# A change to a kernel

A Trainium2 kernel in Tile for eight cores. Each change is traced through the code before it is run; then its result is given, and at the end why.

## The inputs

From the reference program:

~~~python
D_MODEL = 1024
BATCH = 1
SEQ = 512
DEPTH = 1
CHUNK = 64
Q_BLOCK = 128
MEM_LEN = 256
HEAD_DIM = 64
BR_W = 512
N_BRANCH = 4
A_HEADS = BR_W // (2 * HEAD_DIM)
F_HEADS = BR_W // HEAD_DIM
CONV_W = BR_W
CONV_K = 31
SC_W = BR_W
SC_K = 3
IN_COLS = 3 * BR_W + (3 * BR_W + F_HEADS) + 2 * CONV_W + 3 * SC_W
X_HEADS = 4
X_HEAD_DIM = 128
X_W = X_HEADS * X_HEAD_DIM
D_FF = 2816
FFN_K = 3
EPS = 1e-6
kernel_name = "hybrid_parallel_gated_streaming_encoder"
_drawn_inputs = setup_float32
def setup_float32(seed: int = 0) -> dict:
    key = jax.random.key(0)
    ks = iter(jax.random.split(key, 48))
    L, D = DEPTH, D_MODEL
    def nrm(shape, scale):
        return jax.random.normal(next(ks), shape, jnp.float32) * scale
    def gain(shape):
        return 1.0 + nrm(shape, 0.05)
    return {
        "x": nrm((BATCH, SEQ, D), 1.0),
        "mem": nrm((BATCH, MEM_LEN, D), 1.0),
        "norm_mix_pre": gain((L, D)),
        "norm_mix_post": gain((L, D)),
        "w_in": nrm((L, D, IN_COLS), D ** -0.5),
        "b_fgt": 2.0 + nrm((L, F_HEADS), 0.1),
        "lam_q1": nrm((L, HEAD_DIM), 0.1),
        "lam_k1": nrm((L, HEAD_DIM), 0.1),
        "lam_q2": nrm((L, HEAD_DIM), 0.1),
        "lam_k2": nrm((L, HEAD_DIM), 0.1),
        "diff_norm": gain((L, 2 * HEAD_DIM)),
        "b_glu": nrm((L, 2 * CONV_W), 0.02),
        "conv_dw": nrm((L, CONV_K, CONV_W), CONV_K ** -0.5),
        "conv_dw_b": nrm((L, CONV_W), 0.02),
        "conv_ln_g": gain((L, CONV_W)),
        "conv_ln_b": nrm((L, CONV_W), 0.02),
        "sc_w": nrm((L, SC_K, SC_W), SC_K ** -0.5),
        "w_branch": nrm((L, N_BRANCH, BR_W, D), BR_W ** -0.5),
        "w_gate": nrm((L, D, N_BRANCH * D), D ** -0.5),
        "b_gate": nrm((L, N_BRANCH * D), 0.02),
        "w_out": nrm((L, D, D), D ** -0.5),
        "norm_x_pre": gain((L, D)),
        "norm_x_post": gain((L, D)),
        "norm_mem": gain((L, D)),
        "w_xq": nrm((L, D, X_W), D ** -0.5),
        "w_xkv": nrm((L, D, 2 * X_W), D ** -0.5),
        "w_xo": nrm((L, X_W, D), X_W ** -0.5),
        "norm_ffn_pre": gain((L, D)),
        "norm_ffn_post": gain((L, D)),
        "w_up": nrm((L, D, 2 * D_FF), D ** -0.5),
        "ffn_dw": nrm((L, FFN_K, 2 * D_FF), FFN_K ** -0.5),
        "ffn_dw_b": nrm((L, 2 * D_FF), 0.02),
        "w_down": nrm((L, D_FF, D), D_FF ** -0.5),
    }
def setup_float32(seed=0):
    import zlib
    import numpy as np
    out = dict(_drawn_inputs(seed))
    spreads = {}
    factors = {'b_fgt': 40.664,
     'lam_q1': 200.0,
     'lam_k2': 200.0,
     'b_glu': 7.569,
     'conv_dw_b': 4.499,
     'conv_ln_g': 2.99,
     'conv_ln_b': 8.0,
     'b_gate': 8.0,
     'ffn_dw_b': 4.171,
     'diff_norm': 3.879,
     'lam_k1': 8.0}
    for name, (base, spread) in spreads.items():
        noise = np.random.default_rng([zlib.crc32(name.encode()), seed]).standard_normal(out[name].shape)
        drawn = base * np.exp(spread * noise) if base else spread * noise
        out[name] = __import__('jax').numpy.asarray(drawn.astype(out[name].dtype))
    for name, factor in factors.items():
        out[name] = (out[name] * factor).astype(out[name].dtype)
    return out
def setup_inputs():
    return {k: jnp.asarray(v).astype(jnp.bfloat16) for k, v in setup_float32(0).items()}
~~~

## The kernel

This version passes the check below. Parts that the changes do not touch are left out, as marked.

~~~python
from concourse import mybir
import concourse.bass as bass
BF = mybir.dt.bfloat16
F32 = mybir.dt.float32
A = mybir.AluOpType
ACTF = mybir.ActivationFunctionType
AX = mybir.AxisListType
G = [list(range(8))]
EPS = 1e-6
SH = ("core_a", "core_b", "hbm")
def input_shard_spec():
    return {
# ... lines 13 to 21 left out
def kernel(tc, ins, outs):
    nc = tc.nc
    V, S, P, T, SY = nc.vector, nc.scalar, nc.gpsimd, nc.tensor, nc.sync
    out = outs[0]
    x, mem = ins["x"][0], ins["mem"][0]
    w_in, w_gate, w_up = ins["w_in"][0], ins["w_gate"][0], ins["w_up"][0]
# ... lines 28 to 33 left out
    def after(i, j):
        tc.add_manual_dep(i.ins, j.ins.name, dep_sync, reason="pace")
    def order(i, j):
        tc.add_manual_dep(i.ins, j.ins.name, dep_order, reason="order")
# ... lines 38 to 47 left out
                return i
            return call
    V, S, T = Pinned(nc.vector), Pinned(nc.scalar), Pinned(nc.tensor)
    from contextlib import ExitStack
    with ExitStack() as es:
        C = es.enter_context(tc.sbuf_pool(name="c", bufs=1))
# ... lines 54 to 61 stand in the diff
            return PM.tile(list(shape), dt, tag="mm", name="mm")
        def sc_(shape=(128, 512), dt=F32):
            return PA.tile(list(shape), dt, tag="sc", name="sc")
        def tp(shape=(128, 1024), dt=BF):
            return PT.tile(list(shape), dt, tag="tp", name="tp")
        def sm(shape=(128, 512), dt=F32):
            return PS.tile(list(shape), dt, tag="sm", name="sm")
        warm = C.tile([128, 512], BF, name="warm")
        V.memset(warm[:], 0.0)
        ident = C.tile([128, 128], BF, name="ident")
        P.memset(ident[:], 1.0)
        P.affine_select(out=ident[:], in_=ident[:], pattern=[[-1, 128]], compare_op=A.is_equal, fill=0.0, base=0, channel_multiplier=1)
        epsc = C.tile([128, 1], F32, name="epsc")
        V.memset(epsc[:], EPS)
        prow = C.tile([64, 128], BF, name="prow")
        V.memset(prow[:], 0.0)
# ... lines 78 to 80 left out
        csall = K.tile([128, 8, 2, 256], BF, name="csall")
# ... lines 82 to 87 left out
        cc = es.enter_context(tc.collective(
            replica_groups=G, sems=10,
            shared_outs=[stall[:], csall[:], afall[:], xkvall[:], mixT[:], hfall[:], rsb[:], finall[:]]))
        def send(sem, dst, src, acq, **kw):
            inc = cc.remote_dma_broadcast_einops(dst, src, remote_sem=cc.sems[sem], **kw)
            t = cc.last_trigger
# ... lines 94 to 99 stand in the diff
        w_in_r = w_in.rearrange("(k p) c -> p k c", p=128)
        base = (spid // 4) * 1536 + (spid % 4) * 128
        def load_qkv(i):
            SY.dma_start(out=wqkv[:, :, i * 128:(i + 1) * 128], in_=w_in_r[:, :, bass.ds(base + i * 512, 128)])
        load_qkv(2)
        SY.dma_start(out=wqkv[:, :, 384:386], in_=w_in_r[:, :, bass.ds((spid % 4) * 2 + 3072, 2)])
# ... lines 106 to 108 left out
        SY.dma_start(out=bft[:], in_=ins["b_fgt"][:, bass.ds((spid % 4) * 2, 2)].to_broadcast([128, 2]))
        crow = C.tile([48, 64], BF, name="crow")
        SY.dma_start(out=crow[32:34, :], in_=ins["b_glu"][0].rearrange("(u c) -> u c", u=2)[:, bass.ds(spid * 64, 64)])
        wcs = W.tile([128, 8, 5, 64], BF, name="wcs")
        def load_cs(i):
            SY.dma_start(out=wcs[:, :, i, :], in_=w_in_r[:, :, bass.ds(spid * 64 + (3080 + i * 512), 64)])
        load_cs(0)
        load_cs(1)
        SY.dma_start(out=prow[32:36, :], in_=ins["b_gate"][0].rearrange("(n c) -> n c", n=4)[:, bass.ds(spid * 128, 128)])
        for i in range(2, 5):
            load_cs(i)
        wg = W.tile([128, 8, 4, 128], BF, name="wg", tag="w2")
        wg_r = w_gate.rearrange("(k p) c -> p k c", p=128)
        pace = []
        for n in range(4):
            pace.append(SY.dma_start(out=wg[:, :, n, :], in_=wg_r[:, :, bass.ds(spid * 128 + n * 1024, 128)]))
# ... lines 125 to 127 left out
        pace.append(SY.dma_start(out=wxkv[:], in_=ins["w_xkv"][0].rearrange("(k p) c -> p k c", p=128)))
        wbr = ins["w_branch"][0]
# ... lines 130 to 135 left out
        bup = ins["ffn_dw"][0]
        bub = ins["ffn_dw_b"][0]
        for gv in range(2):
            for kt in range(3):
                w = 128 if kt < 2 else 96
                SY.dma_start(out=prow2[gv * 9 + kt * 3: gv * 9 + kt * 3 + 3, 0:w],
# ... lines 142 to 149 stand in the diff
        P.affine_select(out=mask2[:, 1, :], in_=mask2[:, 1, :], pattern=[[-1, 128]], compare_op=A.is_ge, fill=-1e30, base=0, channel_multiplier=1)
        vm2 = C.tile([128, 2, 2, 128], BF, name="vm2")
        P.memset(vm2[:], 1.0)
        P.memset(vm2[:, 1, 0, 64:128], 0.0)
        P.memset(vm2[:, 1, 1, 0:64], 0.0)
        ftab = C.tile([128, 2], F32, name="ftab")
        P.memset(ftab[:, 0:1], 0.0)
        P.memset(ftab[:, 1:2], 1.0)
        tri = C.tile([128, 512], F16, name="tri")
        P.memset(tri[:], 1.0)
        P.affine_select(out=tri[:, 0:128], in_=tri[:, 0:128], pattern=[[1, 128]], compare_op=A.is_ge, fill=0.0, base=0, channel_multiplier=-1)
        mhalf = C.tile([128, 4], F32, name="mhalf")
        P.memset(mhalf[:], -0.5)
        onef = C.tile([1, 128], F32, name="onef")
        P.memset(onef[:], 1.0)
        ones1k = C.tile([128, 128], F32, name="ones1k")
        P.memset(ones1k[:], 1.0 / 1024)
        P.dma_start(out=crow[0:31, :], in_=ins["conv_dw"][0])
        P.dma_start(out=crow[31:32, :], in_=ins["conv_dw_b"][:])
        P.dma_start(out=crow[34:35, :], in_=ins["conv_ln_g"][:])
        P.dma_start(out=crow[35:36, :], in_=ins["conv_ln_b"][:])
        P.dma_start(out=crow[36:39, :], in_=ins["sc_w"][0])
        lamt = C.tile([1, 4, 64], BF, name="lamt")
        for i, n in enumerate(("lam_q1", "lam_k1", "lam_q2", "lam_k2")):
            P.dma_start(out=lamt[:, i, :], in_=ins[n][:])
        P.dma_start(out=prow[36:37, :], in_=ins["diff_norm"][:])
        P.dma_start(out=prow[8:16, :], in_=ins["norm_mem"][0].rearrange("(k p) -> k p", p=128))
        P.dma_start(out=prow[16:24, :], in_=ins["norm_x_pre"][0].rearrange("(k p) -> k p", p=128))
        P.dma_start(out=prow[24:32, :], in_=ins["norm_ffn_pre"][0].rearrange("(k p) -> k p", p=128))
        identf = C.tile([128, 128], F32, name="identf")
        V.tensor_copy(identf[:], ident[:])
        pairs = C.tile([128, 64], F32, name="pairs")
        V.tensor_tensor(pairs[:], identf[:, 0:64], identf[:, 64:128], A.add)
        pair = C.tile([128, 2, 64], F32, name="pair")
        V.tensor_scalar(pair[:], pairs[:].unsqueeze(1).to_broadcast([128, 2, 64]), 1.0 / 1024, None, A.mult)
        s16 = C.tile([128, 16], F32, name="s16")
        V.tensor_reduce(s16[:], identf[:].rearrange("p (r j) -> p j r", j=16), AX.X, A.add)
# ... lines 187 to 190 left out
        pw = mm()
# ... lines 192 to 195 left out
        hT = W.tile([128, 8, 512], BF, name="hT", tag="w4")
        xn = K.tile([128, 4, 1024], BF, name="xn", tag="b1")
# ... lines 198 to 202 left out
        gmix = C.tile([128, 8], F32, name="gmix")
        def rstd(dst, src, **kw):
            S.activation(dst, src, ACTF.Ln, bias=epsc[:], **kw)
            return S.activation(dst, dst, ACTF.Exp, scale=-0.5)
        def tt(t):
            return slice(t * 128, (t + 1) * 128)
        def square(t):
            sqj = R.tile([128, 1024], BF, name="sqj", tag="st%d" % (t % 2))
            if t % 2 == 0:
                S.activation(sqj[:], xs[:, t, :], ACTF.Square, accum_out=ss[:, t:t + 1])
            else:
                V.tensor_tensor_reduce(sqj[:], xs[:, t, :], xs[:, t, :], 1.0, 0.0, A.mult, A.add, ss[:, t:t + 1])
        def scale(t):
            rstd(rs[:, t:t + 1], ss[:, t:t + 1], scale=1.0 / 1024)
        def xnorm(t):
# ... lines 218 to 236 stand in the diff
            V.tensor_copy(fg[:, 2 * b:2 * b + 2, :], pvs[b][:, :, 128:130])
        def vevict(b):
            V.tensor_tensor(v0[:, 2 * b:2 * b + 2, :], pvs[b][:, :, 0:128], vm[:, 0:1, :].to_broadcast([128, 2, 128]), A.mult)
            V.tensor_tensor(v1[:, 2 * b:2 * b + 2, :], pvs[b][:, :, 0:128], vm[:, 1:2, :].to_broadcast([128, 2, 128]), A.mult)
        pqk = [sc_(), sc_()]
        def qk(i, t0, t1):
            cols = slice(t0 * 128, t1 * 128)
            for k in range(8):
                T.matmul(pqk[i][:, cols], lhsT=wqkv[:, k, i * 128:(i + 1) * 128], rhs=hT[:, k, cols], start=(k == 0), stop=(k == 7),
                         skip_group_check=True)
        square(0)
        square(1)
        scale(0)
# ... lines 250 to 293 stand in the diff
        V.scalar_tensor_tensor(fa[:], f1[:], -1.0, f1[:], A.mult, A.max)
        fe = C.tile([128, 4, 2], F32, name="fe")
        S.activation(fe[:], fa[:], ACTF.Exp, scale=-1.0)
        fl = C.tile([128, 4, 2], F32, name="fl")
        lnop = S.activation(fl[:], fe[:], ACTF.Ln, bias=1.0)
        V.tensor_scalar(f1[:], f1[:], 0.0, None, A.min)
# ... lines 300 to 333 stand in the diff
            for c in range(2):
                T.matmul(sc[c][:, L - 128:L], lhsT=ident[:], rhs=mask[:], start=False, stop=True, skip_group_check=True)
        def a_exp(i):
            L = 128 * (i + 1)
            rst[i] = rsum = R.tile([128, 2], F32, name="rsum")
            nmx = R.tile([128, 2], F32, name="nmx")
            pet[i] = pe = R.tile([128, 2, 512], BF, name="pe")
            for c in range(2):
                st = R.tile([128, 512], F32, name="st%d" % c)
                V.tensor_tensor_reduce(st[:, 0:L], sct[i][c][:, 0:L], cb[:, c, 0:L], -0.125, 3e38, A.add, A.min, nmx[:, c:c + 1])
                S.activation(pe[:, c, 0:L], st[:, 0:L], ACTF.Exp, bias=nmx[:, c:c + 1], scale=-1.0, accum_out=rsum[:, c:c + 1])
        ptst = {}
        def a_turn(i):
            for c in range(2):
                ptp = tp([128, 4, 128])
                for j in range(i + 1):
                    T.transpose(ptp[:, j, :], pet[i][:, c, j * 128:(j + 1) * 128], ident[:])
                ptst[i, c] = pts = R.tile([128, 4, 128], BF, name="pts%d" % c)
                if c == 0:
                    V.tensor_copy(pts[:, 0:i + 1, :], ptp[:, 0:i + 1, :])
                else:
                    S.copy(pts[:, 0:i + 1, :], ptp[:, 0:i + 1, :])
        def a_values(i):
            avt[i] = av = sm([128, 2, 128])
            for c in range(2):
                vv = (v0, v1)[c]
                for j in range(i + 1):
                    T.matmul(av[:, c, :], lhsT=ptst[i, c][:, j, :], rhs=vv[:, j, :], start=(j == 0), stop=(j == i))
        def a_norm(i):
            rsum, av = rst[i], avt[i]
            V.reciprocal(rsum[:], rsum[:])
            V.tensor_tensor(rsum[:, 1:2], rsum[:, 1:2], coef[:], A.mult)
            ya = R.tile([128, 128], F32, name="ya")
            V.tensor_scalar(ya[:], av[:, 0, :], rsum[:, 0:1], None, A.mult)
            V.scalar_tensor_tensor(ya[:], av[:, 1, :], rsum[:, 1:2], ya[:], A.mult, A.add)
# ... lines 369 to 429 stand in the diff
        P.memset(u2[64:128, 0:29], 0.0)
        P.memset(u2[64:128, 541:542], 0.0)
        V.scalar_tensor_tensor(u2[0:64, 30:286], psg[0:64, 0, :], ccol[0:64, 32:33], glu[0:64, :], A.add, A.mult)
# ... lines 433 to 514 stand in the diff
        var = C.tile([128, 4], F32, name="var")
        V.tensor_tensor(var[:], stt[:, 0], stt[:, 0], A.mult)
        V.tensor_tensor(var[:], stt[:, 1], var[:], A.subtract)
        V.tensor_scalar(var[:], var[:], 0.0, EPS, A.max, A.add)
# ... lines 519 to 527 stand in the diff
        pyn = tp([128, 2, 128])
        for b in range(4):
            h = b // 2
            T.transpose(pyn[h * 64:(h + 1) * 64, b % 2, :], yn[:, b, :], ident[:], tile_position=(0, h * 64))
        dd = K.tile([128, 256], BF, name="dd")
        V.tensor_scalar(dd[:], pyn[:].rearrange("p a t -> p (a t)"), chalf[:, 34:35], chalf[:, 35:36], A.mult, A.add)
        tc_ = K.tile([128, 256], BF, name="tc_")
        ctanh = S.activation(tc_[:], dd[:], ACTF.Tanh)
# ... lines 536 to 543 stand in the diff
        for k in range(4):
            pace.append(SY.dma_start(out=wo[:, 2 * k:2 * k + 2, :], in_=wo_r[:, 2 * k:2 * k + 2, :]))
        xo_ = K.tile([128, 512], BF, name="xo_")
        for h in range(2):
            SY.dma_start(out=xo_[h * 64:(h + 1) * 64, :], in_=x[bass.ds(spid * 64, 64), h * 512:(h + 1) * 512])
        gb = {}
        for n in ("norm_mix_post", "norm_x_post", "norm_ffn_post"):
            gb[n] = C.tile([128, 512], BF, name="g_" + n)
            for h in range(2):
                SY.dma_start(out=gb[n][h * 64:(h + 1) * 64, :], in_=ins[n][:, h * 512:(h + 1) * 512].to_broadcast([64, 512]))
        wxq = W.tile([128, 8, 512], BF, name="wxq", tag="w2")
        wxq_r = ins["w_xq"][0].rearrange("(k p) c -> p k c", p=128)
# ... lines 556 to 558 left out
        wxo_r = ins["w_xo"][0].rearrange("(k p) c -> p k c", p=128)
# ... lines 560 to 563 left out
        for gv in range(2):
            for k in range(2):
                pace.append(SY.dma_start(out=wu[:, 4 * k:4 * k + 4, gv, :], in_=wu_r[:, 4 * k:4 * k + 4, bass.ds(spid * 352 + gv * 2816, 352)]))
        wd = W.tile([128, 3, 1024], BF, name="wd", tag="w1")
        wdn = ins["w_down"][0]
        pace.append(SY.dma_start(out=wd[:, 0:2, :], in_=wdn[0:256].rearrange("(k p) c -> p k c", p=128)))
        pace.append(SY.dma_start(out=wd[0:96, 2, :], in_=wdn[256:352]))
        for a, b in zip(pace, pace[2:]):
            after(b, a)
        S.activation(C.tile([128, 1], F32, name="dln")[:], epsc[:], ACTF.Ln)
        mix = K.tile([128, 512], BF, name="mix")
        prods = [R.tile([128, 512], BF, name="prc%d" % n, tag=t) for n, t in enumerate(("pe", "pe", "pts0", "pts0"))]
        def br_cs(n):
            ps = mm()
            for k in range(8):
                T.matmul(ps[:], lhsT=wbcs[n * 64:(n + 1) * 64, k, :], rhs=csall[n * 64:(n + 1) * 64, k].rearrange("p h t -> p (h t)"),
                         start=(k == 0), stop=(k == 7))
            V.tensor_tensor(prods[2 + n][:], gate[:, 2 + n, :], ps[:], A.mult)
        def br_af(n):
            ps = sc_()
            for k in range(4):
                T.matmul(ps[:], lhsT=wb[:, n, k, :], rhs=afall[:, n * 4 + k, :], start=(k == 0), stop=(k == 3))
            V.tensor_tensor(prods[n][:], gate[:, n, :], ps[:], A.mult)
        br_cs(1)
        br_af(0)
        V.tensor_tensor(prods[3][:], prods[3][:], prods[0][:], A.add)
        br_af(1)
        V.tensor_tensor(prods[3][:], prods[3][:], prods[1][:], A.add)
        br_cs(0)
        V.tensor_tensor(mix[:], prods[3][:], prods[2][:], A.add)
        t_mix = send(5, mixT[:], mix[:], mixT[:], rearrange="R p (S t) -> S p R t")
        mss = C.tile([128, 2], F32, name="mss")
        mT = K.tile([128, 8, 256], BF, name="mT")
        for t in range(2):
            sqj = R.tile([128, 1024], BF, name="sqj", tag="st%d" % (t % 2))
            S.activation(sqj[:], ms[:, t, :], ACTF.Square, accum_out=mss[:, t:t + 1])
            V.tensor_scalar(mss[:, t:t + 1], mss[:, t:t + 1], 1.0 / 1024, EPS, A.mult, A.add)
            P.tensor_tensor(mss[:, t:t + 1], mss[:, t:t + 1], mhalf[:, 0:1], A.pow)
            V.tensor_scalar(ms[:, t, :], ms[:, t, :], mss[:, t:t + 1], None, A.mult)
            pt = tp([128, 8, 128])
            for k in range(8):
                T.transpose(pt[:, k, :], ms[:, t, k * 128:(k + 1) * 128], ident[:])
            V.tensor_tensor(mT[:, :, t * 128:(t + 1) * 128], pt[:], pcol[:, 8:16].unsqueeze(2).to_broadcast([128, 8, 128]), A.mult)
        px = sm([128, 256])
# ... lines 608 to 610 left out
        S.copy(xkvm[:], px[:])
        send(4, xkvall[:], xkvm[:], xkvall[:], repeat="R p f -> S p R f")
        xv = K.tile([128, 2, 512], BF, name="xv")
        for mb in range(2):
            pt = tp([128, 4, 128])
            for h in range(4):
                T.transpose(pt[:, h, :], xkvall[:, 4 + h, mb * 128:(mb + 1) * 128], ident[:])
# ... lines 618 to 634 left out
        def post_norm(py, g, res, nm, full=True):
# ... lines 636 to 643 left out
            V.scalar_tensor_tensor(xf[:], yg[:], r1[:], res[:], A.mult, A.add)
            return xb, xf
        def gain_T(xb, c0, nm):
            pt = tp([128, 4, 2, 64])
            for j in range(4):
                T.transpose(pt[:, j].rearrange("p h t -> p (h t)"), xb[:, j * 128:(j + 1) * 128], ident[:])
            xT = K.tile([128, 2, 4, 64], BF, name="xT" + nm)
            V.tensor_tensor(xT[:].rearrange("p h j t -> p j h t"), pt[:],
                            pcol[:, c0:c0 + 8].rearrange("p (h j) -> p j h", h=2).unsqueeze(3).to_broadcast([128, 4, 2, 64]), A.mult)
            return xT
        py = mm()
        for k in range(8):
            for h in range(2):
                T.matmul(py[h * 64:(h + 1) * 64, :], lhsT=mixT[:, k, :], rhs=wo[:, k, h * 512:(h + 1) * 512],
                         start=(k == 0), stop=(k == 7), tile_position=(0, h * 64))
# ... lines 659 to 661 left out
        pq = mm([128, 4, 64])
# ... lines 663 to 667 left out
        psx2 = mm([128, 2, 256])
        for hp in range(2):
            for e in range(2):
                T.matmul(psx2[e * 64:(e + 1) * 64, hp, :], lhsT=xq[:, hp * 2 + e, :], rhs=xkvall[:, hp * 2 + e, :],
                         start=True, stop=True, tile_position=(0, e * 64))
        xnm = C.tile([128, 2], F32, name="xnm")
        V.tensor_reduce(xnm[:], psx2[:], AX.X, A.max, negate=True)
# ... lines 675 to 677 left out
        for hp in range(2):
            S.activation(xp[:, hp, :], psx2[:, hp, :], ACTF.Exp, bias=xnm[:, hp:hp + 1], scale=r2[:], accum_out=xsum[:, hp:hp + 1])
        V.reciprocal(xsum[:], xsum[:])
        ptx = tp([128, 2, 2, 128])
        for hp in range(2):
            V.tensor_scalar(xp[:, hp, :], xp[:, hp, :], xsum[:, hp:hp + 1], None, A.mult)
            for mb in range(2):
                T.transpose(ptx[:, hp, mb, :], xp[:, hp, mb * 128:(mb + 1) * 128], ident[:])
        xpT = K.tile([128, 2, 2, 128], BF, name="xpT")
        V.tensor_copy(xpT[:], ptx[:])
        pox = mm([128, 4, 64])
# ... lines 689 to 693 left out
        S.copy(oxT[:], pox[:])
        pxo = mm()
        for k in range(4):
            for h in range(2):
                T.matmul(pxo[h * 64:(h + 1) * 64, :], lhsT=oxT[:, k, :], rhs=wxo[:, k, h * 512:(h + 1) * 512],
                         start=(k == 0), stop=(k == 3), tile_position=(0, h * 64))
# ... lines 700 to 703 left out
        V.tensor_scalar(sd[:], pairs[:], s1[:], None, A.mult)
        prb = sm([128, 64])
# ... lines 706 to 709 left out
        V.tensor_tensor(hfn[:], hfT[:].rearrange("p h j t -> p (h j) t"), rb[:].unsqueeze(1).to_broadcast([128, 8, 64]), A.mult)
        send(6, hfall[:], hfn[:], hfall[:], repeat="R p k t -> S p k R t")
        junk = C.tile([128, 1], F32, name="junk")
        S.activation(junk[:], epsc[:], ACTF.Silu)
        act = K.tile([128, 3, 512], BF, name="act")
        for kt in range(3):
# ... lines 716 to 722 stand in the diff
                c0 = gv * 9 + kt * 3
                cbias = 18 + gv * 3 + kt
                z = R.tile([128, 514], BF, name="z%d" % gv, tag="st%d" % gv)
                u = R.tile([128, 512], BF, name="u%d" % gv, tag=("pe", "pts0")[gv])
                P.memset(z[:, 0:2], 0.0)
                S.copy(z[0:w, 2:514], ps[0:w, :])
                V.tensor_scalar(u[0:w, :], z[0:w, 2:514], fcol[0:w, c0 + 2:c0 + 3], fcol[0:w, cbias:cbias + 1], A.mult, A.add)
                V.scalar_tensor_tensor(u[0:w, :], z[0:w, 1:513], fcol[0:w, c0 + 1:c0 + 2], u[0:w, :], A.mult, A.add)
                V.scalar_tensor_tensor(u[0:w, :], z[0:w, 0:512], fcol[0:w, c0:c0 + 1], u[0:w, :], A.mult, A.add)
                uu.append(u)
            sg = R.tile([128, 512], BF, name="sg", tag="pts1")
            lastsilu = S.activation(sg[0:w, :], uu[0][0:w, :], ACTF.Silu)
            V.tensor_tensor(act[0:w, kt, :].rearrange("p (m s j) -> p s m j", s=8, m=4),
                            sg[0:w, :].rearrange("p (s m j) -> p s m j", s=8, m=4),
                            uu[1][0:w, :].rearrange("p (s m j) -> p s m j", s=8, m=4), A.mult)
        S.activation(junk[:], epsc[:], ACTF.Ln)
        dn = K.tile([128, 2, 4, 512], BF, name="dn", tag="b1")
# ... lines 740 to 746 stand in the diff
        for h in range(2):
            for m in range(4):
                T.matmul(pd[h, m][:], lhsT=act[0:96, 2, m * 128:(m + 1) * 128], rhs=wd[0:96, 2, h * 512:(h + 1) * 512], start=False, stop=True)
                if m % 2 == 0:
                    S.copy(dn[:, h, m, :], pd[h, m][:])
                else:
                    V.tensor_copy(dn[:, h, m, :], pd[h, m][:])
            send(7 + h, rsb[:, h], dn[:, h], rsb[:, h], rearrange="R (S j) m c -> S (R j) m c", sizes={"S": 8})
        pf = mm()
        for h in range(2):
            for m in range(4):
                T.matmul(pf[h * 64:(h + 1) * 64, :], lhsT=sel[:, m, :], rhs=rsb[:, h, m, :], start=(m == 0), stop=(m == 3),
                         tile_position=(0, h * 64))
        fin, _ = post_norm(pf, gb["norm_ffn_post"], x2, "e", full=False)
        send(9, finall[:], fin[:], finall[:], repeat="R p f -> S p R f")
        for h in range(2):
            SY.dma_start(out=out[0].rearrange("(r t) (h c) -> h t r c", r=8, h=2)[h], in_=finall[h * 64:(h + 1) * 64])
~~~

## The check

Each version is built for the chip and then run in the instruction-level simulator with its race detector on. The run must end, and the outputs must be finite and agree with the reference within bounds. A version can fail by a data race, a semaphore race, a deadlock, NaN or inf, wrong values, a read of memory that it has not written, or a refusal by the build. The simulator fills memory that was never written with NaN and refuses most reads of bytes that still belong to an earlier tile. Tile gives a tile its slot at its first write; tiles of one tag take their slots in the order in which the code first writes them, while other ready work may be reordered; a deadlock over slots is found when the kernel is built.

## Change 1, to the kernel above

~~~diff
--- before.py
+++ after.py
@@ -54,8 +54,8 @@
         W = es.enter_context(tc.sbuf_pool(name="w", bufs=1))
         K = es.enter_context(tc.sbuf_pool(name="k", bufs=1))
         R = es.enter_context(tc.sbuf_pool(name="r", bufs=2))
-        PM = es.enter_context(tc.psum_pool(name="pm", bufs=3))
-        PA = es.enter_context(tc.psum_pool(name="pa", bufs=2))
+        PM = es.enter_context(tc.psum_pool(name="pm", bufs=2))
+        PA = es.enter_context(tc.psum_pool(name="pa", bufs=3))
         PT = es.enter_context(tc.psum_pool(name="pt", bufs=2))
         PS = es.enter_context(tc.psum_pool(name="ps", bufs=1))
         def mm(shape=(128, 512), dt=F32):
@@ -94,6 +94,8 @@
             cc.wait_inc(cc.sems[sem], inc, acquire=[acq])
             return t
         xs = W.tile([128, 4, 1024], BF, name="xs", tag="w3")
+        prow1 = C.tile([8, 128], BF, name="prow1")
+        nc.scalar.dma_start(out=prow1[:], in_=ins["norm_mix_pre"][0].rearrange("(k p) -> k p", p=128))
         for t in range(4):
             SY.dma_start(out=xs[:, t, :], in_=x[t * 128:(t + 1) * 128, :])
         wqkv = W.tile([128, 8, 386], BF, name="wqkv", tag="w1")
@@ -142,8 +144,6 @@
                              in_=bup[:, bass.ds(spid * 352 + (gv * 2816 + kt * 128), w)])
                 SY.dma_start(out=prow2[18 + gv * 3 + kt: 19 + gv * 3 + kt, 0:w],
                              in_=bub.unsqueeze(0)[:, bass.ds(spid * 352 + (gv * 2816 + kt * 128), w)])
-        prow1 = C.tile([8, 128], BF, name="prow1")
-        P.dma_start(out=prow1[:], in_=ins["norm_mix_pre"][0].rearrange("(k p) -> k p", p=128))
         mask2 = C.tile([128, 2, 128], BF, name="mask2")
         P.memset(mask2[:], 0.0)
         P.memset(mask2[0:64, 0, 64:128], -1e30)
@@ -218,19 +218,19 @@
             V.tensor_scalar(xn[:, t, :], xs[:, t, :], rs[:, t:t + 1], None, A.mult)
         pts_ = {}
         def turn(t):
-            pts_[t] = pt = tp([128, 8, 128])
+            pts_[t] = ab = [tp([128, 5, 128]), mm([128, 3, 128], BF)]
             for k in range(8):
-                T.transpose(pt[:, k, :], xn[:, t, k * 128:(k + 1) * 128], ident[:])
+                T.transpose(ab[k // 5][:, k % 5, :], xn[:, t, k * 128:(k + 1) * 128], ident[:])
         def evict(t):
-            pt = pts_[t]
-            V.tensor_tensor(hT[:, 0:4, tt(t)], pt[:, 0:4, :], gmix[:, 0:4].unsqueeze(2).to_broadcast([128, 4, 128]), A.mult)
-            for k in range(4, 8):
-                S.activation(hT[:, k, tt(t)], pt[:, k, :], ACTF.Copy, scale=gmix[:, k:k + 1])
+            a, b = pts_[t]
+            V.tensor_tensor(hT[:, 0:5, tt(t)], a[:], gmix[:, 0:5].unsqueeze(2).to_broadcast([128, 5, 128]), A.mult)
+            for k in range(5, 8):
+                S.activation(hT[:, k, tt(t)], b[:, k - 5, :], ACTF.Copy, scale=gmix[:, k:k + 1])
         pvs = {}
         def vproj(t):
             bb = t % 2
             if bb == 0:
-                pvs[t // 2] = mm([128, 2, 130])
+                pvs[t // 2] = (sm, sc_)[t // 2]([128, 2, 130])
             for k in range(8):
                 T.matmul(pvs[t // 2][:, bb, :], lhsT=hT[:, k, tt(t)], rhs=wqkv[:, k, 256:386], start=(k == 0), stop=(k == 7))
         def fget(b):
@@ -250,44 +250,42 @@
         square(2)
         xnorm(0)
         turn(0)
-        pp1 = sm([128, 8], BF)
+        pp1 = mm([128, 8], BF)
         T.transpose(pp1[:, 0:8], prow1[:], ident[0:8, 0:8])
-        V.tensor_copy(gmix[:], pp1[:, 0:8])
         square(3)
         scale(1)
         scale(2)
+        V.tensor_copy(gmix[:], pp1[:, 0:8])
         xnorm(1)
         turn(1)
+        scale(3)
+        xnorm(2)
         evict(0)
-        xnorm(2)
-        scale(3)
+        turn(2)
+        xnorm(3)
         vproj(0)
-        turn(2)
         evict(1)
-        xnorm(3)
+        turn(3)
         vproj(1)
-        turn(3)
         evict(2)
         qk(0, 0, 2)
         vproj(2)
+        evict(3)
+        fget(0)
+        vproj(3)
+        qk(0, 2, 4)
+        fget(1)
         vgrp = vpid // 4
         mask = C.tile([128, 128], BF, name="mask")
         V.tensor_copy(mask[:].unsqueeze(1), mask2[:, bass.ds(vgrp, 1), :])
-        vm = C.tile([128, 2, 128], BF, name="vm")
-        V.tensor_copy(vm[:].unsqueeze(1), vm2[:, bass.ds(vgrp, 1), :, :])
         isF = C.tile([128, 1], F32, name="isF")
         V.tensor_copy(isF[:], ftab[:, bass.ds(vgrp, 1)])
         isA = C.tile([128, 1], F32, name="isA")
         V.tensor_scalar(isA[:], isF[:], -1.0, 1.0, A.mult, A.add)
         isF8 = C.tile([128, 1], F32, name="isF8")
         V.tensor_scalar(isF8[:], isF[:], -8.0, None, A.mult)
-        evict(3)
-        fget(0)
-        qk(0, 2, 3)
-        vproj(3)
-        fget(1)
-        qk(0, 3, 4)
-        qk(1, 0, 4)
+        expo = C.tile([128, 1], F32, name="expo")
+        V.tensor_scalar(expo[:], isA[:], -0.5, None, A.mult)
         f1 = C.tile([128, 4, 2], F32, name="f1")
         V.tensor_tensor(f1[:], fg[:], bft[:].unsqueeze(1).to_broadcast([128, 4, 2]), A.add)
         fa = C.tile([128, 4, 2], F32, name="fa")
@@ -300,34 +298,60 @@
         V.tensor_tensor(f1[:], f1[:], fl[:], A.subtract)
         fhl = C.tile([128, 4, 2], F16, name="fhl")
         V.tensor_scalar(fhl[:], f1[:], isF8[:], 60000.0, A.mult, A.min)
-        vevict(0)
+        vm = C.tile([128, 2, 128], BF, name="vm")
+        V.tensor_copy(vm[:].unsqueeze(1), vm2[:, bass.ds(vgrp, 1), :, :])
+        S.activation(C.tile([128, 1], F32, name="dtanh")[:], epsc[:], ACTF.Tanh)
+        qk(1, 0, 4)
         vevict(1)
         S.copy(qT[:], pqk[0][:])
         V.tensor_copy(kT[:], pqk[1][:])
+        vevict(0)
+        psg = mm([128, 2, 256])
+        def c_in(i):
+            for k in range(8):
+                for th in range(2):
+                    T.matmul(psg[th * 64:(th + 1) * 64, i, :], lhsT=wcs[:, k, i, :], rhs=hT[:, k, th * 256:(th + 1) * 256],
+                             start=(k == 0), stop=(k == 7), tile_position=(0, th * 64))
+        c_in(0)
+        ccp = mm([128, 128], BF)
+        T.transpose(ccp[0:64, 0:39], crow[0:39, :], ident[0:39, 0:39])
+        T.transpose(ccp[64:128, 0:39], crow[0:39, :], ident[0:39, 0:39], tile_position=(0, 64))
+        ccol = C.tile([128, 39], F32, name="ccol")
+        V.tensor_copy(ccol[:], ccp[:, 0:39])
+        chalf = C.tile([128, 39], F32, name="chalf")
+        V.tensor_scalar(chalf[:], ccol[:], 0.5, None, A.mult)
+        cw = C.tile([128, 16], BF, name="cw")
+        P.memset(cw[64:128, 15:16], 0.0)
+        V.tensor_copy(cw[0:64, :], chalf[0:64, 0:31:2])
+        V.tensor_copy(cw[64:128, 0:15], chalf[64:128, 1:30:2])
+        id2 = C.tile([128, 64], BF, name="id2")
+        V.tensor_copy(id2[:], pairs[:])
+        dw2 = C.tile([128, 16, 64], BF, name="dw2")
+        P.tensor_tensor(dw2[:], id2[:].unsqueeze(1).to_broadcast([128, 16, 64]), cw[:].unsqueeze(2).to_broadcast([128, 16, 64]), A.mult)
+        cbias = C.tile([128, 1], F32, name="cbias")
+        P.memset(cbias[64:128, :], 0.0)
+        V.tensor_copy(cbias[0:64, :], ccol[0:64, 31:32])
+        id2x = C.tile([128, 65], BF, name="id2x")
+        V.memset(id2x[:, 64:65], 1.0)
+        V.tensor_copy(id2x[:, 0:64], pairs[:])
         cb = K.tile([128, 2, 512], F32, name="cb")
-        pcb = [mm(), mm()]
+        pcb = [sc_(), sc_()]
         for h in range(2):
             ps = pcb[h]
             for b in range(4):
                 T.matmul(ps[:, b * 128:512], lhsT=fhl[:, b, h:h + 1].to_broadcast([128, 128]),
                          rhs=tri[:, 0:512 - b * 128], start=(b == 0), stop=(b == 3), skip_group_check=True)
-        lp = C.tile([1, 2, 64], F32, name="lp")
-        V.tensor_tensor(lp[:], lamt[:].rearrange("p (a b) c -> p a b c", b=2)[:, :, 0, :],
-                        lamt[:].rearrange("p (a b) c -> p a b c", b=2)[:, :, 1, :], A.mult)
-        lsum = C.tile([1, 2], F32, name="lsum")
-        V.tensor_reduce(lsum[:], lp[:], AX.X, A.add)
-        lex = C.tile([1, 2], F32, name="lex")
-        S.activation(lex[:], lsum[:], ACTF.Exp)
-        nlam = C.tile([1, 1], F32, name="nlam")
-        V.tensor_tensor(nlam[:], lex[:, 1:2], lex[:, 0:1], A.subtract)
-        V.tensor_scalar(nlam[:], nlam[:], -0.2, None, A.add)
         S.copy(cb[:, 0, :], pcb[0][:])
         V.tensor_copy(cb[:, 1, :], pcb[1][:])
         afT = K.tile([128, 512], BF, name="afT")
         sct, pet, rst, avt, ybt = {}, {}, {}, {}, {}
         def a_scores(i):
             L = 128 * (i + 1)
-            sct[i] = sc = [sc_(), sc_()]
+            if L <= 256:
+                pair_ = sc_([128, 2, 256])
+                sct[i] = sc = [pair_[:, 0, :], pair_[:, 1, :]]
+            else:
+                sct[i] = sc = [sc_(), sc_()]
             for c in range(2):
                 T.matmul(sc[c][:, 0:L], lhsT=qT[c * 64:(c + 1) * 64, i * 128:(i + 1) * 128], rhs=kT[c * 64:(c + 1) * 64, 0:L],
                          start=True, stop=False, skip_group_check=True)
@@ -369,61 +393,23 @@
             ysq = R.tile([128, 128], F32, name="ysq")
             yss = R.tile([128, 1], F32, name="yss")
             V.tensor_tensor_reduce(ysq[:], ya[:], ya[:], 1.0 / 128, EPS, A.mult, A.add, yss[:])
-            P.tensor_tensor(yss[:], yss[:], mhalf[:, 0:1], A.pow)
+            P.tensor_tensor(yss[:], yss[:], expo[:], A.pow)
             return ya, yss
         def a_scale(i, ya, yss):
-            V.tensor_scalar(yss[:], yss[:], isA[:], isF[:], A.mult, A.add)
             ybt[i] = yb = R.tile([128, 128], BF, name="yb")
-            V.tensor_scalar(yb[:], ya[:], yss[:], None, A.mult)
+            S.activation(yb[:], ya[:], ACTF.Copy, scale=yss[:])
         def a_out(i):
             yt = tp([128, 128])
             T.transpose(yt[:], ybt[i][:], ident[:])
             S.activation(afT[:, i * 128:(i + 1) * 128], yt[:], ACTF.Copy, scale=geff[:])
         a_scores(0)
-        psg = mm([128, 2, 256])
-        for i in range(2):
-            for k in range(8):
-                for th in range(2):
-                    T.matmul(psg[th * 64:(th + 1) * 64, i, :], lhsT=wcs[:, k, i, :], rhs=hT[:, k, th * 256:(th + 1) * 256],
-                             start=(k == 0), stop=(k == 7), tile_position=(0, th * 64))
-        lps = sm([128, 1])
-        T.matmul(lps[:], lhsT=onef[:], rhs=nlam[:], start=True, stop=True)
-        coeft = C.tile([128, 2], F32, name="coeft")
-        V.memset(coeft[:], 1.0)
-        V.tensor_copy(coeft[:, 0:1], lps[:])
-        coef = C.tile([128, 1], F32, name="coef")
-        V.tensor_copy(coef[:], coeft[:, bass.ds(vgrp, 1)])
-        pp2 = sm([128, 128], BF)
-        T.transpose(pp2[:, 0:64], prow[:], ident[0:64, 0:64])
-        pcol = C.tile([128, 64], F32, name="pcol")
-        V.tensor_copy(pcol[:], pp2[:, 0:64])
-        bgh = C.tile([128, 4], F32, name="bgh")
-        V.tensor_scalar(bgh[:], pcol[:, 32:36], 0.5, None, A.mult)
-        geff = C.tile([128, 1], F32, name="geff")
-        V.tensor_scalar(geff[:], pcol[:, 36:37], 0.8, None, A.mult)
-        V.tensor_scalar(geff[:], geff[:], isA[:], isF[:], A.mult, A.add)
-        ccp = sm([128, 128], BF)
-        T.transpose(ccp[0:64, 0:39], crow[0:39, :], ident[0:39, 0:39])
-        T.transpose(ccp[64:128, 0:39], crow[0:39, :], ident[0:39, 0:39], tile_position=(0, 64))
-        ccol = C.tile([128, 39], F32, name="ccol")
-        V.tensor_copy(ccol[:], ccp[:, 0:39])
-        chalf = C.tile([128, 39], F32, name="chalf")
-        V.tensor_scalar(chalf[:], ccol[:], 0.5, None, A.mult)
-        cw = C.tile([128, 16], BF, name="cw")
-        P.memset(cw[64:128, 15:16], 0.0)
-        V.tensor_copy(cw[0:64, :], chalf[0:64, 0:31:2])
-        V.tensor_copy(cw[64:128, 0:15], chalf[64:128, 1:30:2])
-        id2 = C.tile([128, 64], BF, name="id2")
-        V.tensor_copy(id2[:], pairs[:])
-        dw2 = C.tile([128, 16, 64], BF, name="dw2")
-        P.tensor_tensor(dw2[:], id2[:].unsqueeze(1).to_broadcast([128, 16, 64]), cw[:].unsqueeze(2).to_broadcast([128, 16, 64]), A.mult)
-        cbias = C.tile([128, 1], F32, name="cbias")
-        P.memset(cbias[64:128, :], 0.0)
-        V.tensor_copy(cbias[0:64, :], ccol[0:64, 31:32])
+        a_scores(1)
+        c_in(1)
         a_exp(0)
+        a_exp(1)
         glu = K.tile([128, 256], BF, name="glu")
         gl = S.activation(glu[:], psg[:, 1, :], ACTF.Tanh, bias=chalf[:, 33:34], scale=0.5)
-        a_scores(1)
+        a_turn(0)
         V.tensor_scalar(glu[:], glu[:], 1.0, None, A.add)
         u2 = K.tile([128, 542], BF, name="u2")
         P.memset(u2[0:64, 0:30], 0.0)
@@ -433,82 +419,102 @@
         V.scalar_tensor_tensor(u2[64:128, 285:541], psg[64:128, 0, :], ccol[64:128, 32:33], glu[64:128, :], A.add, A.mult)
         V.tensor_copy(u2[64:128, 29:285], u2[0:64, 30:286])
         V.tensor_copy(u2[0:64, 286:542], u2[64:128, 285:541])
-        a_turn(0)
-        psx = mm([128, 2, 256])
-        psc = mm([128, 256])
+        a_scores(2)
+        pss = {}
         def s_in(i):
-            dst = {2: psx[:, 0, :], 3: psx[:, 1, :], 4: psc[:]}[i]
+            if i == 2:
+                pss[0] = mm([128, 2, 256])
+            if i == 4:
+                pss[1] = mm([128, 256])
+            dst = pss[1][:] if i == 4 else pss[0][:, i - 2, :]
             for k in range(8):
                 for th in range(2):
                     T.matmul(dst[th * 64:(th + 1) * 64, :], lhsT=wcs[:, k, i, :], rhs=hT[:, k, th * 256:(th + 1) * 256],
                              start=(k == 0), stop=(k == 7), tile_position=(0, th * 64))
         s_in(2)
-        a_exp(1)
+        a_exp(2)
         a_values(0)
+        a_turn(1)
         pc = mm()
-        for m in range(16):
-            a = m % 2
-            T.matmul(pc[a * 64:(a + 1) * 64, :], lhsT=dw2[:, m, :], rhs=u2[:, 2 * m:2 * m + 512],
-                     start=(m < 2), stop=(m >= 14), tile_position=(0, a * 64))
-        a_scores(2)
+        def c_dw(m0):
+            for m in range(m0, m0 + 8):
+                a = m % 2
+                T.matmul(pc[a * 64:(a + 1) * 64, :], lhsT=dw2[:, m, :], rhs=u2[:, 2 * m:2 * m + 512],
+                         start=(m < 2), stop=(m >= 14), tile_position=(0, a * 64))
+        c_dw(0)
+        lp = C.tile([1, 2, 64], F32, name="lp")
+        V.tensor_tensor(lp[:], lamt[:].rearrange("p (a b) c -> p a b c", b=2)[:, :, 0, :],
+                        lamt[:].rearrange("p (a b) c -> p a b c", b=2)[:, :, 1, :], A.mult)
+        lsum = C.tile([1, 2], F32, name="lsum")
+        V.tensor_reduce(lsum[:], lp[:], AX.X, A.add)
+        lex = C.tile([1, 2], F32, name="lex")
+        S.activation(lex[:], lsum[:], ACTF.Exp)
+        nlam = C.tile([1, 1], F32, name="nlam")
+        V.tensor_tensor(nlam[:], lex[:, 1:2], lex[:, 0:1], A.subtract)
+        V.tensor_scalar(nlam[:], nlam[:], -0.2, None, A.add)
+        lps = tp([128, 1], F32)
+        T.matmul(lps[:], lhsT=onef[:], rhs=nlam[:], start=True, stop=True)
+        coeft = C.tile([128, 2], F32, name="coeft")
+        V.memset(coeft[:], 1.0)
+        V.tensor_copy(coeft[:, 0:1], lps[:])
+        coef = C.tile([128, 1], F32, name="coef")
+        V.tensor_copy(coef[:], coeft[:, bass.ds(vgrp, 1)])
+        pp2 = tp([128, 128])
+        T.transpose(pp2[:, 0:64], prow[:], ident[0:64, 0:64])
+        pcol = C.tile([128, 64], F32, name="pcol")
+        V.tensor_copy(pcol[:], pp2[:, 0:64])
+        bgh = C.tile([128, 4], F32, name="bgh")
+        V.tensor_scalar(bgh[:], pcol[:, 32:36], 0.5, None, A.mult)
+        geff = C.tile([128, 1], F32, name="geff")
+        V.tensor_scalar(geff[:], pcol[:, 36:37], 0.8, None, A.mult)
+        V.tensor_scalar(geff[:], geff[:], isA[:], isF[:], A.mult, A.add)
         y0 = a_norm(0)
-        a_turn(1)
+        a_scores(3)
+        a_values(1)
+        a_scale(0, *y0)
+        a_out(0)
+        a_exp(3)
+        c_dw(8)
+        a_turn(2)
+        y1 = a_norm(1)
         ycT = K.tile([128, 512], BF, name="ycT")
         S.activation(ycT[:], pc[:], ACTF.Identity, bias=cbias[:])
-        a_exp(2)
-        a_scale(0, *y0)
-        a_out(0)
-        a_values(1)
         s_in(3)
-        a_scores(3)
-        y1 = a_norm(1)
-        a_turn(2)
-        pyc = mm([128, 4, 64])
+        pyc = tp([128, 4, 65], F32)
         for b in range(4):
-            T.matmul(pyc[:, b, :], lhsT=ycT[:, b * 128:(b + 1) * 128], rhs=id2[:], start=True, stop=True)
-        s_in(4)
+            T.matmul(pyc[:, b, :], lhsT=ycT[:, b * 128:(b + 1) * 128], rhs=id2x[:], start=True, stop=True)
         yv = K.tile([128, 4, 64], F32, name="yv")
-        V.tensor_copy(yv[:], pyc[:])
+        S.copy(yv[:], pyc[:, :, 0:64])
         ysqc = K.tile([128, 4, 64], F32, name="ysqc")
-        S.activation(ysqc[:], pyc[:], ACTF.Square)
+        S.activation(ysqc[:], pyc[:, :, 0:64], ACTF.Square)
         stm = C.tile([128, 2, 4], F32, name="stm")
-        V.tensor_reduce(stm[:, 0, :], yv[:], AX.X, A.add)
+        V.tensor_copy(stm[:, 0, :].unsqueeze(2), pyc[:, :, 64:65])
         V.tensor_reduce(stm[:, 1, :], ysqc[:], AX.X, A.add)
         send(0, stall[:], stm[:].rearrange("p a b -> p (a b)"), stall[:], repeat="R p f -> S p R f")
-        a_exp(3)
+        a_values(2)
         a_scale(1, *y1)
         a_out(1)
-        a_values(2)
+        a_turn(3)
+        y2 = a_norm(2)
+        s_in(4)
         sxb = K.tile([128, 2, 256], BF, name="sxb")
-        S.copy(sxb[:], psx[:])
+        S.copy(sxb[:], pss[0][:])
         gate = K.tile([128, 4, 512], BF, name="gate")
         pgs = {}
-        def g_mm(n):
-            pgs[n] = ps = mm()
-            for k in range(8):
-                T.matmul(ps[:], lhsT=wg[:, k, n, :], rhs=hT[:, k, :], start=(k == 0), stop=(k == 7))
+        def g_mm(n, h):
+            if h == 0:
+                pgs[n] = mm()
+            for k in range(h * 4, h * 4 + 4):
+                T.matmul(pgs[n][:], lhsT=wg[:, k, n, :], rhs=hT[:, k, :], start=(k == 0), stop=(k == 7))
         def g_ev(n):
             S.activation(gate[:, n, :], pgs[n][:], ACTF.Tanh, bias=bgh[:, n:n + 1], scale=0.5)
             V.tensor_scalar(gate[:, n, :], gate[:, n, :], 0.5, 0.5, A.mult, A.add)
-        g_mm(0)
-        y2 = a_norm(2)
-        a_turn(3)
-        g_ev(0)
+        a_values(3)
         a_scale(2, *y2)
         a_out(2)
-        w2 = K.tile([128, 258], BF, name="w2")
-        P.memset(w2[0:64, 0:2], 0.0)
-        V.tensor_tensor(w2[:, 2:258], psc[:], sxb[:, 0, :], A.mult)
-        V.tensor_copy(w2[64:128, 0:2], w2[0:64, 256:258])
-        yS = K.tile([128, 256], BF, name="yS")
-        V.tensor_scalar(yS[:], w2[:, 2:258], ccol[:, 38:39], None, A.mult)
-        V.scalar_tensor_tensor(yS[:], w2[:, 1:257], ccol[:, 37:38], yS[:], A.mult, A.add)
-        V.scalar_tensor_tensor(yS[:], w2[:, 0:256], ccol[:, 36:37], yS[:], A.mult, A.add)
-        V.tensor_tensor(yS[:], yS[:], sxb[:, 1, :], A.mult)
-        send(1, csall[64:128], yS[:], csall[64:128], repeat="R (h c) t -> S c R h t", sizes={"h": 2})
-        a_values(3)
-        g_mm(1)
+        g_mm(0, 0)
         y3 = a_norm(3)
+        g_mm(0, 1)
         stt = C.tile([128, 2, 4], F32, name="stt")
         V.tensor_reduce(stt[:].rearrange("p a b -> p (a b)"), stall[:].rearrange("p r s -> p s r"), AX.X, A.add)
         V.tensor_scalar(stt[:], stt[:], 1.0 / 512, None, A.mult)
@@ -519,9 +525,19 @@
         P.tensor_tensor(var[:], var[:], mhalf[:], A.pow)
         a_scale(3, *y3)
         a_out(3)
-        g_ev(1)
         send(2, afall[:], afT[:], afall[:], repeat="R p f -> S p R f")
-        g_mm(2)
+        g_ev(0)
+        w2 = K.tile([128, 258], BF, name="w2")
+        P.memset(w2[0:64, 0:2], 0.0)
+        V.tensor_tensor(w2[:, 2:258], pss[1][:], sxb[:, 0, :], A.mult)
+        V.tensor_copy(w2[64:128, 0:2], w2[0:64, 256:258])
+        yS = K.tile([128, 256], BF, name="yS")
+        V.tensor_scalar(yS[:], w2[:, 2:258], ccol[:, 38:39], None, A.mult)
+        V.scalar_tensor_tensor(yS[:], w2[:, 1:257], ccol[:, 37:38], yS[:], A.mult, A.add)
+        V.scalar_tensor_tensor(yS[:], w2[:, 0:256], ccol[:, 36:37], yS[:], A.mult, A.add)
+        V.tensor_tensor(yS[:], yS[:], sxb[:, 1, :], A.mult)
+        send(1, csall[64:128], yS[:], csall[64:128], repeat="R (h c) t -> S c R h t", sizes={"h": 2})
+        g_mm(1, 0)
         yn = K.tile([128, 4, 64], BF, name="yn")
         for b in range(4):
             V.tensor_scalar(yn[:, b, :], yv[:, b, :], stt[:, 0, b:b + 1], var[:, b:b + 1], A.subtract, A.mult)
@@ -536,8 +552,13 @@
         yC = K.tile([128, 256], BF, name="yC")
         V.scalar_tensor_tensor(yC[:], tc_[:], 1.0, dd[:], A.add, A.mult)
         send(3, csall[0:64], yC[:], csall[0:64], repeat="R (h c) t -> S c R h t", sizes={"h": 2})
-        g_mm(3)
+        g_mm(1, 1)
+        g_ev(1)
+        g_mm(2, 0)
+        g_mm(2, 1)
         g_ev(2)
+        g_mm(3, 0)
+        g_mm(3, 1)
         g_ev(3)
         wo = W.tile([128, 8, 1024], BF, name="wo")
         wo_r = ins["w_out"][0].rearrange("(k p) c -> p k c", p=128)
@@ -716,7 +737,7 @@
             w = 128 if kt < 2 else 96
             uu = []
             for gv in range(2):
-                ps = (mm, sc_)[gv]()
+                ps = (sc_, mm)[gv]()
                 for k in range(8):
                     T.matmul(ps[0:w, :], lhsT=wu[:, k, gv, kt * 128:kt * 128 + w], rhs=hfall[:, k].rearrange("p r t -> p (r t)"),
                              start=(k == 0), stop=(k == 7))
@@ -740,7 +761,7 @@
         def tpf():
             return tp((128, 512), F32)
         pd = {}
-        for (h, m), f in zip([(h, m) for h in range(2) for m in range(4)], (tpf, tpf, sm, mm, sc_, mm, sc_, mm)):
+        for (h, m), f in zip([(h, m) for h in range(2) for m in range(4)], (tpf, tpf, sm, sc_, mm, sc_, mm, sc_)):
             pd[h, m] = f()
             for kt in range(2):
                 T.matmul(pd[h, m][:], lhsT=act[:, kt, m * 128:(m + 1) * 128], rhs=wd[:, kt, h * 512:(h + 1) * 512], start=(kt == 0), stop=False)
~~~

### Trace

1. The hunks in order.
 - Pools: PM goes 3→2 and PA 2→3; with PT 2 and PS 1 the total stays at 8 banks.
 - `prow1` moves to a DMA on the ACT queue; the Pool DMA goes.
 - `turn`/`evict` split each block into a `tp` tile of 5 and an `mm` tile of 3; `pvs` moves to `sm` and `sc_`; `pp1` moves to `mm`.
 - The projection order changes; `expo` is new; `vm`, `ccp`, `ccol`, `chalf`, `cw`, `dw2`, `cbias` move; `id2x` is new; `pcb` goes to `sc_`; the lambda chain `lp`..`nlam` moves later.
 - `a_scores` puts both score maps into one `sc_` tile for L <= 256; `a_norm` uses `expo`; `a_scale` moves to S.
 - The attention order changes: `a_exp(2)` now precedes `a_norm(0)`, and `a_exp(3)` precedes `a_norm(1)`.
 - `pyc` becomes [128,4,65] with a ones column; the gate matmuls are split in halves; w2/yS move; the tags in the FFN and `pd` are swapped.

2. `prow1`: the DMA writes [8,128], then `T.transpose(pp1[:, 0:8], prow1[:], ident[0:8, 0:8])` reads it under the same name, and Tile supplies the wait. It closes.

3. `turn`: k=0 goes to ab[0][0], k=4 to ab[0][4], k=5 to ab[1][0], k=7 to ab[1][2]. `evict` reads 0:5 from `a` and `k - 5` = 0..2 from `b`. Bytes are 1280 and 768, within one bank. The indices agree.

4. Do the `mm` slots run out at two? The order is pw, t0, pp1, t1, t2, t3, psg, ccp, pss0, pc, pss1, pgs0. pp1 is released by the `gmix` copy before `turn(1)`. t0 and t1 go with their evicts ahead of t2 and t3. psg and ccp hold both slots; ccp goes at `ccol`, and psg at the u2 writes, before `s_in(2)` and `c_dw(0)`. pss1 takes pc's slot after `ycT`; pgs0 follows `sxb`; pgs1 follows `g_ev(0)` and w2. It closes.

5. `sc` with three slots: pqk[0], pvs[1] and pqk[1] are written in that order, since the slot comes at first write. All three are released by `qT`, `vevict(1)` and `kT` before `pcb`. Then come pair 0, pair 1, two tiles for i=2 and two for i=3, the last four after the `a_exp` calls that release slots. `sm` has one slot: pvs[0] goes at `vevict(0)`, and every `a_values(i+1)` follows `a_norm(i)`. Both close.

6. Names moved: `chalf` precedes `glu`; `coef` precedes `a_norm(0)`; `geff` precedes `a_out(0)`; `bgh` precedes `g_ev(0)`. `expo` is -0.5 for isA=1 and 0 for isA=0, so the power is rsqrt or 1, which equals the old blend. `pyc` holds 4·65·4 = 1040 bytes. Each row of `pairs` sums to 1, so the ones column gives the same channel sum.

7. Now the shared score tile. The first loop writes `sc[c][:, 0:L]` with `start=True, stop=False` for c=0 and then c=1; a second loop adds the mask with `start=False`. For i=0, c=0 writes columns 0:128 and c=1 writes columns 256:384 of one bank. The Trainium skill's PSUM page states that a `first_mm` matmul clears the written bits of the whole 2 KiB bank on the quadrants it writes. So c=1 clears c=0's bits, and c=0's mask matmul overwrites columns 0:128 instead of adding. The scores of map 0 are replaced by the mask there; for i=1 columns 128:256 are lost. `skip_group_check=True` silences the group check. This gives finite wrong values if the kernel runs. The two matmuls also come from row tiles 0 and 64 into one bank; PSUM accesses from different row tiles can conflict.

8. Next the rotating tiles under the new attention order. R has `bufs=2`, and `rsum` has a tag of its own, so two slots. First writes are `accum_out=rsum[:, c:c + 1]` in `a_exp(0)`, `a_exp(1)`, `a_exp(2)`, `a_exp(3)`. The last reader of rsum 0 is `V.scalar_tensor_tensor(ya[:], av[:, 1, :], rsum[:, 1:2], ...)` in `a_norm(0)`. So does the Exp of `a_exp(2)` on S wait for `a_norm(0)`? Yes: slots 0 and 1 belong to rsum 0 and rsum 1, and neither norm has come yet. In the old order `a_norm(0)` stood before `a_exp(2)`.

9. Can `a_norm(0)` proceed while that Exp waits? It needs av 0, from `a_values(0)`, fed by `a_turn(0)`, which is earlier. It also needs `coef` in `V.tensor_tensor(rsum[:, 1:2], rsum[:, 1:2], coef[:], A.mult)`. `coef` comes from `lps`, that from `nlam`, and that from `S.activation(lex[:], lsum[:], ACTF.Exp)`. The moved lambda chain puts this S instruction after `a_exp(2)`. S is `Pinned(nc.scalar)`, and the helper `order` stands just above; the body of `Pinned` is among lines left out. Its name and the explicit interleaving point to program order per engine. With that order: Exp of `a_exp(2)` → slot of rsum 0 → `a_norm(0)` → `coef` → `lex` → behind Exp of `a_exp(2)`. That is a cycle. Before the change `lex` stood ahead of all scores.

10. `a_exp(3)` similarly waits for `a_norm(1)`. There the V work in between (`a_turn(2)` c=0 copy) depends on T and on pet 2 only, and `coef` is already made, so this wait alone resolves. `pe` with two slots: pe 0 is released by `a_turn(0)` and pe 1 by `a_turn(1)`, both earlier than the third and fourth writers. It closes.

11. Tail: `pd` takes two tp, one sm, three sc and two mm tiles, matching the pools. The FFN swap stays within them.

12. Weighing: the slot cycle of step 9 is met first, while the kernel is built, provided S keeps program order. If S were free to hoist `lex`, the kernel would run and step 7 would give wrong values, or a bank conflict of row tiles would be reported. The forecast is a deadlock over `rsum` slots, with wrong values as the runner-up.

Verdict before the run: it deadlocks (chance of passing: 3 in 100).

### Result

The version deadlocked.

~~~text
concourse.bass_interp.DeadlockException: Deadlock detected!
Tile rsum_578 (needed by I-583, InstActivation from kernel.py::44) is waiting for a slot of tag 'rsum' (without tag= or offset=, a tile's tag is its name) of pool 'r' (bufs=2); all of that tag's slots are held by rsum_518, rsum_527.
Tile wxq_912 (needed by I-913, InstDMACopy from kernel.py::578) is waiting for a slot of tag 'w2' of pool 'w' (bufs=1); all of that tag's slots are held by wg_168.
If the tiles on a line above must be live at the same time, raise bufs= for their tag or give some of them another tag.
Core 0, ins I-586, InstActivation from kernel.py::44 deadlocked waiting for instruction I-583, InstActivation from kernel.py::44 to start in instruction I-586
Core 0, ins I-599, InstTensorCopy from kernel.py::44 deadlocked waiting for instruction I-586, InstActivation from kernel.py::44 to start in instruction I-599
Core 0, ins I-624, InstTensorCopy from kernel.py::44 deadlocked waiting for instruction I-622, Inst
~~~

## Trying a fix

Steps 8 and 9 found it: rsum_578 is the third `rsum`, I-583 the first Exp of `a_exp(2)`, rsum_518 and rsum_527 the two unnormalised tiles. The repair needs separate `rsum` slots; hoisting `lex` alone leaves `pp2` waiting behind that Exp. Step 7's bit clearing is mended too.

~~~diff
--- before.py
+++ after.py
@@ -356,9 +356,8 @@
                 T.matmul(sc[c][:, 0:L], lhsT=qT[c * 64:(c + 1) * 64, i * 128:(i + 1) * 128], rhs=kT[c * 64:(c + 1) * 64, 0:L],
                          start=True, stop=False, skip_group_check=True)
-            for c in range(2):
                 T.matmul(sc[c][:, L - 128:L], lhsT=ident[:], rhs=mask[:], start=False, stop=True, skip_group_check=True)
         def a_exp(i):
             L = 128 * (i + 1)
-            rst[i] = rsum = R.tile([128, 2], F32, name="rsum")
+            rst[i] = rsum = R.tile([128, 2], F32, name="rsum", tag="rsum%d" % (i // 2))
             nmx = R.tile([128, 2], F32, name="nmx")
             pet[i] = pe = R.tile([128, 2, 512], BF, name="pe")
~~~

Two tags of two slots hold all four `rsum` tiles, so no Exp waits for a norm to free an `rsum` slot, whether through `lex` or through `pp2`. The cost is two slots of 8 bytes of data per partition. Each map's mask is added before the next start clears the bits, and a full-height matmul now stands between the two row tiles. A left-out line or another hidden fault remains the risk; passing is likely. Chance of passing: 84 in 100.

The patched version failed with a data race.

~~~text
concourse.bass_interp.WorkerRaceCondition: Worker process crashed during simulation: 1 (exit code 1), 2 (exit code 1), 3 (exit code 1), 4 (exit code 1), 5 (exit code 1), 6 (exit code 1), 7 (exit code 1), 8 (exit code 1)
Worker 1 raised bass_rust.PsumBankConflict: PSUM bank conflict (core 0): PE WRITE(sc_492) and the earlier PE WRITE(sc_492) both use PSUM bank 3, partitions 0-31, and nothing orders them: the earlier instruction is PE instruction #254 and engine PE is only synchronized with PE instructions through #200. PSUM collision: two Tensor Engine matmuls from different row tiles (stationary operands at SBUF partitions 0 and 64, tiling mode 64x128) write the same PSUM bank quadrant (partitions 0-127 and 0-127) without ordering. The PE array runs different row tiles of one tiling mode concurrently; on trn2 [cut]
[cut]
~~~

### A second try, on top of the first

The build no longer stops on a slot, so the `rsum` deadlock is gone and a fault that it hid shows; the first patch fell short on the second danger of step 7. Core 0 reports two PE writes to sc_492, bank 3, with stationary operands at SBUF partitions 0 and 64. These are the matmuls with `lhsT=qT[c * 64:(c + 1) * 64, ...]` for c=0 and c=1, which `pair_` puts into one bank. For the race detector, the full-height mask matmul between them does not order them. The message is cut after "on trn2". A repair has to keep each bank to one row tile. Pairing blocks 0 and 1 of the same map does that and keeps the saving of two tiles; giving every map its own tile would undo the packing.

~~~diff
--- before.py
+++ after.py
@@ -349,6 +349,7 @@
             L = 128 * (i + 1)
             if L <= 256:
-                pair_ = sc_([128, 2, 256])
-                sct[i] = sc = [pair_[:, 0, :], pair_[:, 1, :]]
+                if i == 0:
+                    sct[-1] = [sc_([128, 2, 256]), sc_([128, 2, 256])]
+                sct[i] = sc = [p_[:, i, :] for p_ in sct[-1]]
             else:
                 sct[i] = sc = [sc_(), sc_()]
~~~

Each shared bank now sees row tile 0 alone or 64 alone, beside full-height masks, as in the passing kernel's separate banks. Block 0 is complete before block 1's start clears the bits, so its data stay. The four small maps still take two `sc` tiles, released by `a_exp(1)` before `a_scores(2)` needs one and `a_scores(3)` the other. A further hidden fault, in values or left-out lines, is the remaining risk. Chance of passing: 85 in 100.

The patched version passed the check.

The run confirms the patch for the check; it was not run on a chip. It cures both faults. "The repair needs separate `rsum` slots" is too strong: `a_norm(0)` ahead of `a_exp(2)` would also break the cycle, if `a_values(0)` and the lines from `lp` to `coef` move ahead with it. The sentence that hoisting `lex` alone leaves `pp2` waiting behind that Exp is not borne out by the printed code: V reads `lps` for the last time before `pp2` is first written, so the slot of `lps` can serve `pp2` while the other `tp` slot is held. That variant was not run. So is "has to keep each bank to one row tile": a wait would also order them. The loop merge is not proven needed with one map per bank.

## Why change 1 failed

A tile's slot is freed only after its last reader, so on engines in program order a write that needs the slot must not stand ahead, on its own engine, of anything that reader depends on. The rule is the slot rule of the code's pools. Before the change `lex` stood before all scores and `a_norm(0)` before `a_exp(2)`.

The second fault has its own rule, from the Trainium skill's PSUM page: different row tiles must not access one PSUM bank at the same time, and software has to order them. Separate `sc_` tiles for the two maps protected these lines.

On a chip. The build stops while the instructions are being ordered, so no program exists and nothing reaches a chip.

The trace in hindsight. Steps 8 and 9 decided the deadlock. Step 9 rested on `Pinned`, whose body is left out; the message's waits on instructions "to start" support program order. The danger named at the end of step 7, two row tiles in one bank, was confirmed by the first try's run. That step's clearing of written bits was never seen in a run, since the merged loops had removed it by then. Step 5's one pair tile per block is gone in the patched version, which pairs blocks 0 and 1 of each map instead.

To carry over. When instructions are reordered on engines that keep program order, check for each rotating tag whether the write that needs a freed slot now stands ahead, on its own engine, of something the slot's last reader depends on. When tiles are packed into one PSUM bank, check also that matmuls from different row tiles do not meet there with nothing to order them.
